# A change to a kernel

A Trainium2 kernel in Tile. Each change is traced through the code before it is run; then its result is given, and at the end why.

## The inputs

From the reference program:

~~~python
D_MODEL = 1024
BATCH = 1
SEQ = 512
DEPTH = 2
ATTN_HEADS_PER_GROUP = 8
ATTN_HEAD_DIM = 128
ATTN_WINDOWS = (128, 512, 2048)
ATTN_DILATIONS = (1, 4, 16)
N_ATTN_GROUPS = 3
ATTN_BLOCK = 128
ROPE_THETA = 500000.0
ROPE_DIM = ATTN_HEAD_DIM // 4
ATTN_QKV_WIDTH = N_ATTN_GROUPS * 3 * ATTN_HEADS_PER_GROUP * ATTN_HEAD_DIM
ATTN_OUT_WIDTH = ATTN_HEADS_PER_GROUP * ATTN_HEAD_DIM
SSM_EXPAND = 2
SSM_D_INNER = SSM_EXPAND * D_MODEL
SSM_HEAD_DIM = 64
SSM_HEADS = SSM_D_INNER // SSM_HEAD_DIM
SSM_STATE = 128
SSM_GROUPS = 8
SSM_CONV = 4
SSM_CHUNK = 128
SSM_CONV_DIM = SSM_D_INNER + 2 * SSM_GROUPS * SSM_STATE
SSM_IN_WIDTH = SSM_D_INNER + SSM_CONV_DIM + SSM_HEADS
D_FF = 2816
FFN_CONV = 3
NORM_EPS = 1e-5
kernel_name = "hybrid_dilated_attn_mamba2_convffn"
_drawn_inputs = setup_inputs
def setup_inputs(seed: int = 0) -> dict:
    key = jax.random.key(seed)
    ks = jax.random.split(key, 20)
    n_attn = (DEPTH + 1) // 2
    n_ssm = DEPTH // 2
    f32 = jnp.float32
    def nrm(k, shape, scale):
        return jax.random.normal(k, shape, dtype=f32) * scale
    u = jax.random.uniform(ks[7], (n_ssm, SSM_HEADS), dtype=f32)
    dt0 = jnp.exp(u * (math.log(0.1) - math.log(0.001)) + math.log(0.001))
    dt0 = jnp.maximum(dt0, 1e-4)
    dt_bias = dt0 + jnp.log(-jnp.expm1(-dt0))
    a_log = jnp.log(jax.random.uniform(ks[8], (n_ssm, SSM_HEADS), dtype=f32, minval=1.0, maxval=16.0))
    return {
        "x": nrm(ks[0], (BATCH, SEQ, D_MODEL), 1.0),
        "mix_norm_w": 1.0 + nrm(ks[1], (DEPTH, D_MODEL), 0.02),
        "attn_w_qkv": nrm(ks[2], (n_attn, D_MODEL, ATTN_QKV_WIDTH), D_MODEL ** -0.5),
        "attn_w_o": nrm(ks[3], (n_attn, ATTN_OUT_WIDTH, D_MODEL), ATTN_OUT_WIDTH ** -0.5),
        "ssm_w_in": nrm(ks[4], (n_ssm, D_MODEL, SSM_IN_WIDTH), D_MODEL ** -0.5),
        "ssm_conv_w": nrm(ks[5], (n_ssm, SSM_CONV, SSM_CONV_DIM), SSM_CONV ** -0.5),
        "ssm_conv_b": nrm(ks[6], (n_ssm, SSM_CONV_DIM), 0.01),
        "ssm_dt_bias": dt_bias,
        "ssm_a_log": a_log,
        "ssm_d": 1.0 + nrm(ks[9], (n_ssm, SSM_HEADS), 0.1),
        "ssm_norm_w": 1.0 + nrm(ks[10], (n_ssm, SSM_D_INNER), 0.02),
        "ssm_w_out": nrm(ks[11], (n_ssm, SSM_D_INNER, D_MODEL), SSM_D_INNER ** -0.5),
        "ffn_norm_w": 1.0 + nrm(ks[12], (DEPTH, D_MODEL), 0.02),
        "ffn_w_up": nrm(ks[13], (DEPTH, D_MODEL, 2 * D_FF), D_MODEL ** -0.5),
        "ffn_conv_w": nrm(ks[14], (DEPTH, FFN_CONV, 2 * D_FF), FFN_CONV ** -0.5),
        "ffn_conv_b": nrm(ks[15], (DEPTH, 2 * D_FF), 0.01),
        "ffn_w_down": nrm(ks[16], (DEPTH, D_FF, D_MODEL), D_FF ** -0.5),
        "final_norm_w": 1.0 + nrm(ks[17], (D_MODEL,), 0.02),
    }
def setup_inputs(seed=0):
    import zlib
    import numpy as np
    out = dict(_drawn_inputs(seed))
    spreads = {}
    factors = {'ssm_conv_b': 5.482, 'ssm_norm_w': 4.131, 'ffn_conv_b': 5.106, 'final_norm_w': 2.876}
    for name, (base, spread) in spreads.items():
        noise = np.random.default_rng([zlib.crc32(name.encode()), seed]).standard_normal(out[name].shape)
        drawn = base * np.exp(spread * noise) if base else spread * noise
        out[name] = __import__('jax').numpy.asarray(drawn.astype(out[name].dtype))
    for name, factor in factors.items():
        out[name] = (out[name] * factor).astype(out[name].dtype)
    return out
~~~

## The kernel

This version passes the check below.

~~~python
import math
from contextlib import ExitStack
import numpy as np
import concourse.bass as bass
import concourse.tile as tile
from concourse import mybir
from concourse._compat import with_exitstack
F32 = mybir.dt.float32
F32R = mybir.dt.float32r
AF = mybir.ActivationFunctionType
ALU = mybir.AluOpType
P = 128
S = 512
D = 1024
KD = D // P
DFF = 2816
NFF = DFF // P
NH = 8
NG = 3
DIL = 4
HD = 128
ROPE = 32
THETA = 500000.0
NSH = 32
NSG = 8
NCH = S // P
EPS = 1e-5
NEG = -1e30
FF_PARTS = ((0, 8), (8, 8), (16, 6))
C_MIX = 0
C_FFN = C_MIX + 2 * KD
C_FIN = C_FFN + 2 * KD
C_GN = C_FIN + KD
C_SCW = C_GN + 16
C_SCB = C_SCW + 32 * 4
C_FCW = C_SCB + 32
C_FCB = C_FCW + 2 * 44 * 3
C_DSK = C_FCB + 2 * 44
C_DTB = C_DSK + 16
C_ALG = C_DTB + NSH
C_END = C_ALG + NSH
SWAP = [(i + 16) % 32 for i in range(32)]
@with_exitstack
def trunk(ctx: ExitStack, tc: tile.TileContext, A, out):
    nc = tc.nc
    V, SC, G, T = nc.vector, nc.scalar, nc.gpsimd, nc.tensor
    dma = nc.sync.dma_start
    cp = ctx.enter_context(tc.tile_pool(name="cp", bufs=1))
    wr = ctx.enter_context(tc.tile_pool(name="wr", bufs=3))
    wh = ctx.enter_context(tc.tile_pool(name="wh", bufs=5))
    k2 = ctx.enter_context(tc.tile_pool(name="k2", bufs=2))
    sm = ctx.enter_context(tc.tile_pool(name="sm", bufs=4))
    ps = ctx.enter_context(tc.tile_pool(name="ps", bufs=3, space=bass.MemoryType.PSUM))
    att = tc.tile_pool(name="att", bufs=2)
    s3 = att.__enter__()
    def mm_bank(name):
        return ps.tile([P, 512], F32, tag="mm", name=name, bufs=3)
    def aux_bank(name):
        return ps.tile([P, 512], F32, tag="aux", name=name, bufs=3)
    def side_bank(name):
        return ps.tile([P, 512], F32, tag="side", name=name, bufs=2)
    def t2(name, tag, bufs, pool=k2, dtype=F32):
        return pool.tile([P, 512], dtype, tag=tag, name=name, bufs=bufs)
    def high_low(name):
        return t2(f"{name}h", "hl", 16, dtype=F32R), t2(f"{name}l", "hl", 16, dtype=F32R)
    par = cp.tile([P, C_END], F32, tag="par", name="par")
    ident = cp.tile([P, P], F32, tag="ident", name="ident")
    tri = cp.tile([P, P], F32, tag="tri", name="tri")
    ones = cp.tile([P, P], F32, tag="ones", name="ones")
    mhalf = cp.tile([P, 4], F32, tag="mhalf", name="mhalf")
    rcol = cp.tile([P, 4], F32, tag="rcol", name="rcol")
    xh = [cp.tile([P, S], F32R, tag=f"xh{k}", name=f"xh{k}") for k in range(KD)]
    xl = [cp.tile([P, S], F32R, tag=f"xl{k}", name=f"xl{k}") for k in range(KD)]
    rbc = cp.tile([P, S], F32, tag="rbc", name="rbc")
    cp.tile([P, 48], F32, tag="gap", name="gap")
    k2.tile([P, 16], F32, tag="gap2", name="gap2", bufs=1)
    dma(par[:, :C_FFN], A["par"][:, :C_FFN])
    V.memset(ones, 1.0)
    V.memset(mhalf, -0.5)
    SC.copy(rcol, mhalf)
    def col(c):
        return par[:, c : c + 1]
    def load_unit(src, name, n=1024, pieces=1, low=V, at=0):
        raw = wr.tile([P, 1024], F32, tag="raw", name=f"raw_{name}")
        hi, lo = (wh.tile([P, 1088], F32R, tag=t, name=f"{t}_{name}")[:, at : at + 1024] for t in ("hi", "lo"))
        for i in range(pieces):
            s = slice(i * n // pieces, (i + 1) * n // pieces)
            dma(raw[:, s], src[:, s])
            if i < pieces - 1:
                V.tensor_copy(hi[:, s], raw[:, s])
            else:
                SC.copy(hi[:, s], raw[:, s])
            low.tensor_tensor(lo[:, s], raw[:, s], hi.bitcast(F32)[:, s], op=ALU.subtract)
        return hi, lo
    def in_turns(ap):
        return ap.rearrange("p (a b f) -> p b a f", b=4, f=4)
    def long_product(dst, w, x, first, last):
        T.matmul(in_turns(dst), w, in_turns(x), start=first, stop=last)
    def mm3(dst, hi, lo, at, rh, rl, first, last):
        w_h = hi[:, at * P : (at + 1) * P]
        w_l = lo[:, at * P : (at + 1) * P]
        long_product(dst, w_h, rh, first, False)
        long_product(dst, w_h, rl, False, False)
        long_product(dst, w_l, rh, False, last)
    early = {}
    def project(src, name, low=V):
        if name in early:
            return early.pop(name)
        hi, lo = load_unit(src, name, low=low)
        t = mm_bank(name)
        for k in range(KD):
            mm3(t, hi, lo, k, xh[k], xl[k], k == 0, k == KD - 1)
        return t
    def norm_and_project(ssum, srcs):
        units = [(load_unit(src, name), mm_bank(name), name) for src, name in srcs]
        def part(i, ks):
            (hi, lo), t, _ = units[i]
            for k in ks:
                mm3(t, hi, lo, k, xh[k], xl[k], k == 0, k == KD - 1)
        with tc.manual_schedule(engines={mybir.EngineType.PE}):
            part(0, range(KD - 1))
            part(1, range(KD - 1))
            part(0, [KD - 1])
            part(1, [KD - 1])
            inv_rms(ssum, D, rcol)
            part(2, range(5))
            p = along_free(rcol, "rb")
            SC.copy(rbc, p)
            part(2, range(5, KD))
        for _, t, name in units:
            early[name] = t
    def prep(k, src, c_w, ssum):
        split(k, src, c_w)
        square(k, src, ssum)
    def split(k, src, c_w):
        SC.activation(xh[k], src, AF.Copy, scale=col(c_w + k))
        V.scalar_tensor_tensor(
            xl[k], src, col(c_w + k), xh[k].bitcast(F32), op0=ALU.mult, op1=ALU.subtract
        )
    def square(k, src, ssum, add=G):
        if k == 0:
            SC.activation(ssum, src, AF.Square)
        else:
            sq = t2("sq", "sq", 2)[:, : src.shape[-1]]
            SC.activation(sq, src, AF.Square)
            add.tensor_tensor(ssum, ssum, sq, op=ALU.add)
    def inv_rms(ssum, n, r, more=None):
        p = aux_bank("ss")
        cn = r.shape[-1]
        parts = [ssum] if more is None else [ssum, more]
        for i, part in enumerate(parts):
            for j in range(cn):
                T.matmul(
                    p[:, j : j + 1], part[:, j * P : (j + 1) * P], ones[:, 0:1], start=i == 0 and j == 0,
                    stop=i == len(parts) - 1 and j == cn - 1, skip_group_check=True,
                )
        ms = sm.tile([P, 4], F32, tag="ms", name="ms")
        V.tensor_scalar(ms[:, :cn], p[:, 0:cn], 1.0 / n, EPS, op0=ALU.mult, op1=ALU.add)
        G.tensor_tensor(r, ms[:, :cn], mhalf[:, :cn], op=ALU.pow)
    def along_free(r, name):
        p = aux_bank(name)
        for j in range(r.shape[-1]):
            T.matmul(
                p[:, j * P : (j + 1) * P], r[:, j : j + 1].to_broadcast([P, P]), ident,
                start=True, stop=True,
            )
        return p
    def down(n, load, ms, operand, kn, done, width=512, depth=1):
        held = []
        def finish():
            m, p, hi, lo, at = held.pop(0)
            mm3(p, hi, lo, at + kn - 1, *operand(kn - 1), kn == 1, True)
            done(m, p)
        for m in ms:
            hi, lo, at = load(m)
            p = mm_bank(f"{n}{m}")[:, :width]
            for c in range(kn - 1):
                mm3(p, hi, lo, at + c, *operand(c), c == 0, False)
            if len(held) == depth:
                finish()
            held.append((m, p, hi, lo, at))
        while held:
            finish()
    vt = {}
    def v_steps(g, half, pieces=1):
        state = {}
        n = f"v{g}{half}"
        def load(u):
            if u not in state:
                state[u] = load_unit(A["wv"][((g - 1) * 2 + half) * 4 + u], f"{n}{u}", pieces=pieces, at=32)
            return state[u]
        def step(u):
            if u == 0:
                state["p"] = [mm_bank(f"{n}{j}") for j in range(3)] + [aux_bank(f"{n}3")]
            hi, lo = load(u)
            for j in range(4):
                js = slice(j * P, (j + 1) * P)
                for b in range(2):
                    k = 2 * u + b
                    bs = slice(b * 512, (b + 1) * 512)
                    p = state["p"][j]
                    long_product(p, xh[k][:, js], hi[:, bs], k == 0, False)
                    long_product(p, xl[k][:, js], hi[:, bs], False, False)
                    long_product(p, xh[k][:, js], lo[:, bs], False, k == KD - 1)
            if u == 3:
                tiles = []
                for j in range(4):
                    v = t2(f"{n}_{j}", "v", 12, s3)
                    SC.activation(v, state["p"][j], AF.Copy, scale=rcol[:, j : j + 1])
                    tiles.append(v)
                vt[g, half] = tiles
        return load, [lambda u=u: step(u) for u in range(4)]
    ssum = t2("ssum", "ssum", 2)
    xps = []
    load, first = v_steps(1, 0, 2)
    warm = side_bank("warm")
    for _ in range(8):
        T.matmul(warm[:, 0:P], ones, ones, start=True, stop=True)
    with tc.manual_schedule(engines={mybir.EngineType.SP}):
        for k in range(KD):
            xp = t2(f"xp{k}", "v", 12, s3)
            dma(xp, A["xp"][k])
            split(k, xp, C_MIX)
            xps.append(xp)
            if k % 2 == 0:
                load(k // 2)
            elif k < 7:
                first[k // 2]()
        dma(ident, A["ident"])
        dma(par[:, C_FFN:], A["par"][:, C_FFN:])
    for k, xp in enumerate(xps):
        square(k, xp, ssum, V)
    inv_rms(ssum, D, rcol)
    first[3]()
    rb = along_free(rcol, "rb")
    SC.copy(rbc, rb)
    cr = t2("cr", "cr", 1, s3)
    sr = t2("sr", "sr", 1, s3)
    dma(cr, A["ropec"])
    dma(sr[0:ROPE, :], A["ropes"])
    mask = s3.tile([P, 512], F32, tag="mask", name="mask", bufs=1)
    dma(mask, A["mask"])
    V.tensor_tensor(cr, cr, rbc, op=ALU.mult)
    V.tensor_tensor(sr[0:ROPE, :], sr[0:ROPE, :], rbc[0:ROPE, :], op=ALU.mult)
    dma(tri, A["tri"])
    for f in v_steps(2, 0)[1]:
        f()
    qk, v0 = {}, {}
    def in_blocks(ap):
        return ap.rearrange("p (n r l) -> p r n l", n=4, r=DIL)
    def by_residue(ap):
        return ap.rearrange("p (r n l) -> p r n l", n=4, r=DIL)
    def qk_step(h, g, c):
        n = f"qk{h}{g}{c}"
        p = project(A["wqk"][h * 7 + 2 * g + c], n)
        t = t2(n, "qk", 10, s3)
        at, of = (in_blocks, by_residue) if g == 0 else ((lambda ap: ap),) * 2
        V.tensor_tensor(at(t), of(p), of(cr), op=ALU.mult)
        rot = t2("rot" + n, "rot", 2, s3)
        R = slice(0, ROPE)
        V.stream_shuffle(rot[R, :], p[R, :], SWAP)
        G.tensor_tensor(rot[R, :], rot[R, :], sr[R, :], op=ALU.mult)
        G.tensor_tensor(at(t)[R], at(t)[R], of(rot)[R], op=ALU.add)
        qk[h, g, c] = t
    def v0_step(h):
        n = f"v0{h}"
        p = project(A["wqk"][h * 7 + 6], n)
        t = t2("t" + n, "vt", 1, s3)
        V.tensor_tensor(in_blocks(t), by_residue(p), by_residue(rbc), op=ALU.mult)
        pv = aux_bank("pv")
        for j in range(4):
            T.transpose(pv[:, j * P : (j + 1) * P], t[:, j * P : (j + 1) * P], ident)
        v0[h] = t2(n, "v0", 2, s3)
        SC.copy(v0[h], pv)
    def qk_steps(h):
        steps = [lambda g=g, c=c: qk_step(h, g, c) for g in range(NG) for c in range(2)]
        return steps + [lambda: v0_step(h)]
    scale = HD ** -0.5
    oh, ol = [], []
    def attend(h):
        q, kk = ([qk[h, g, c] for g in range(NG)] for c in range(2))
        half = h // 4
        es = slice(h % 4 * P, (h % 4 + 1) * P)
        prs, pts = {}, {}
        own = sm.tile([P, 3, 2, 4], F32, tag="own", name="own", bufs=2)
        oth = sm.tile([P, 2, 2, 4], F32, tag="oth", name="oth", bufs=2)
        neg = sm.tile([P, 2, 4], F32, tag="neg", name="neg", bufs=2)
        def scores(i0):
            for i in (i0, i0 + 1):
                sc = side_bank("sc")
                ii = slice(i * P, (i + 1) * P)
                k0 = P if i == 0 else 0
                T.matmul(sc[:, k0:256], q[0][:, ii], kk[0][:, i * P - P + k0 : (i + 1) * P], start=True, stop=True)
                T.matmul(sc[:, 256:384], q[1][:, ii], kk[1][:, ii], start=True, stop=True)
                T.matmul(sc[:, 384:512], q[2][:, ii], kk[2][:, ii], start=True, stop=True)
                pr = t2("pr", "pr", 7, s3)
                prs[i] = pr
                for w, cs in enumerate((slice(k0, 256), slice(256, 512))):
                    V.tensor_tensor_reduce(
                        out=pr[:, cs], in0=sc[:, cs], in1=mask[:, cs], scale=1.0, scalar=NEG * 2,
                        op0=ALU.add, op1=ALU.max, accum_out=own[:, w, 0, i : i + 1],
                    )
                V.tensor_scalar(neg[:, :, i], own[:, 0:2, 0, i], -scale, None, op0=ALU.mult)
                for w, cs in enumerate((slice(k0, 256), slice(256, 512))):
                    SC.activation(
                        pr[:, cs], pr[:, cs], AF.Exp, bias=neg[:, w, i : i + 1], scale=scale,
                        accum_out=own[:, w, 1, i : i + 1],
                    )
        def join():
            V.tensor_copy(own[:, 2], own[:, 0])
            for a in range(4):
                for b in range(4):
                    V.tensor_copy(oth[32 * b : 32 * b + 32, :, :, a], own[32 * a : 32 * a + 32, 1:3, :, b])
            w = sm.tile([P, 5, 2, 4], F32, tag="join", name="join", bufs=2)
            top, ex, f = w[:, 0], w[:, 1:3], w[:, 3]
            V.tensor_tensor(top, own[:, 0:2, 0], oth[:, :, 0], op=ALU.max)
            V.tensor_tensor(ex[:, 0], own[:, 0:2, 0], top, op=ALU.subtract)
            V.tensor_tensor(ex[:, 1], oth[:, :, 0], top, op=ALU.subtract)
            SC.activation(ex, ex, AF.Exp, scale=scale)
            V.tensor_tensor(f, own[:, 0:2, 1], ex[:, 0], op=ALU.mult)
            V.tensor_tensor(top, oth[:, :, 1], ex[:, 1], op=ALU.mult)
            V.tensor_tensor(f, f, top, op=ALU.add)
            V.reciprocal(f, f)
            V.tensor_tensor(w[:, 4], ex[:, 0], f, op=ALU.mult)
            return w[:, 4]
        def by_key(i):
            k0 = P if i == 0 else 0
            pr = prs[i]
            for w, cs in enumerate((slice(k0, 256), slice(256, 512))):
                V.tensor_scalar(pr[:, cs], pr[:, cs], share[:, w, i : i + 1], None, op0=ALU.mult)
            pp = aux_bank("pp")
            for b in range(k0 // P, 4):
                T.transpose(pp[:, b * P : (b + 1) * P], pr[:, b * P : (b + 1) * P], ident)
            pt = t2("pt", "pt", 4, s3)
            SC.copy(pt[:, k0:], pp[:, k0:])
            pts[i] = pt
        def values(i):
            ii = slice(i * P, (i + 1) * P)
            for b in range(max(i - 1, 0), i + 1):
                T.matmul(
                    po[:, ii], v0[h][:, b * P : (b + 1) * P], pts[i][:, (b - i + 1) * P : (b - i + 2) * P],
                    start=b == max(i - 1, 0), stop=b == i,
                )
            for g in (1, 2):
                T.matmul(
                    pg[:, ii], vt[g, half][i][:, es],
                    pts[i][:, (g + 1) * P : (g + 2) * P], start=g == 1, stop=g == 2,
                )
        scores(0)
        yield
        scores(2)
        yield
        share = join()
        yield
        by_key(0)
        by_key(1)
        yield
        po, pg = aux_bank(f"po{h}"), aux_bank(f"pg{h}")
        values(0)
        by_key(2)
        values(1)
        by_key(3)
        yield
        values(2)
        values(3)
        o = t2(f"o{h}", "o", 1, s3)
        SC.copy(in_blocks(o), by_residue(pg))
        V.tensor_tensor(o, o, po, op=ALU.add)
        o_h, o_l = high_low(f"o{h}")
        SC.copy(o_h, o)
        V.tensor_tensor(o_l, o, o_h.bitcast(F32), op=ALU.subtract)
        oh.append(o_h)
        ol.append(o_l)
    def weave(core, stages, fill):
        cost = [getattr(f, "products", 24) for f in fill]
        done = 0
        for i in range(stages):
            next(core, None)
            while done < len(fill) and sum(cost[:done]) * stages < sum(cost) * (i + 1):
                fill[done]()
                done += 1
    wo_held = {}
    def wo_first(m):
        hi, lo = load_unit(A["wo"][m], f"wo{m}")
        p = mm_bank(f"wo{m}") if m < 3 or m > 4 else (aux_bank, side_bank)[m - 3](f"wo{m}")
        for h in range(NH - 1):
            mm3(p, hi, lo, h, oh[h], ol[h], h == 0, False)
        wo_held[m] = (hi, lo, p)
    for f in qk_steps(0):
        f()
    for h in range(NH):
        if h < NH - 1:
            fill = qk_steps(h + 1)
            if h == NH - 2:
                fill.pop()
        else:
            fill = qk_steps(h)[-1:] + [lambda m=m: wo_first(m) for m in range(4)]
        with ExitStack() as last:
            if h == NH - 1:
                last.enter_context(tc.manual_schedule(engines={mybir.EngineType.PE}))
            weave(attend(h), DIL + 2, fill)
            if h == NH - 1:
                wo_first(4)
        if h == 3:
            for f in v_steps(1, 1)[1] + v_steps(2, 1)[1]:
                f()
    att.__exit__(None, None, None)
    lp = ctx.enter_context(tc.tile_pool(name="lp", bufs=1, reuse_waits="tile"))
    xr = [lp.tile([P, S], F32, tag=f"xr{k}", name=f"xr{k}") for k in range(KD)]
    for k in range(KD):
        dma(xr[k], A["xt"][k])
    def natural(ap):
        return ap.rearrange("p (n l r) -> p n r l", n=4, r=DIL)
    ssum = t2("ssum1", "ssum", 2)
    for m in range(KD):
        if m not in wo_held:
            wo_first(m)
        hi, lo, p = wo_held[m]
        mm3(p, hi, lo, NH - 1, oh[-1], ol[-1], False, True)
        V.tensor_tensor(
            natural(xr[m]), natural(xr[m]), p.rearrange("p (n r l) -> p n r l", n=4, r=DIL),
            op=ALU.add
        )
        prep(m, xr[m], C_FFN, ssum)
    def conv(dst, src, c_w, c_b, taps):
        SC.activation(dst, src, AF.Identity, bias=col(c_b), scale=col(c_w + taps - 1))
        for j in range(1, taps):
            V.scalar_tensor_tensor(
                dst[:, j:], src[:, : S - j], col(c_w + taps - 1 - j), dst[:, j:],
                op0=ALU.mult, op1=ALU.add,
            )
    def ffn(layer, done):
        for part, (c0, cn) in enumerate(FF_PARTS):
            gh, gl = [], []
            for c in range(c0, c0 + cn):
                ab = []
                for gu in range(2):
                    i = 2 * c + gu
                    n = f"u{layer}_{i}"
                    p = project(A["wup"][layer * 44 + i], n)
                    us = t2("us" + n, "us", 3, lp)
                    V.tensor_tensor(us, p, rbc, op=ALU.mult)
                    a = t2("a" + n, "a", 13, lp)
                    conv(a, us, C_FCW + (layer * 44 + i) * 3, C_FCB + layer * 44 + i, 3)
                    ab.append(a)
                SC.activation(ab[0], ab[0], AF.Silu)
                G.tensor_tensor(ab[1], ab[0], ab[1], op=ALU.mult)
                g_h, g_l = high_low(f"g{c}")
                SC.copy(g_h, ab[1])
                G.tensor_tensor(g_l, ab[1], g_h.bitcast(F32), op=ALU.subtract)
                gh.append(g_h)
                gl.append(g_l)
            n = cn * P
            def load(m):
                i = (layer * len(FF_PARTS) + part) * KD + m
                return (*load_unit(A["wdn"][i][:, :n], f"wd{i}", n), 0)
            def add(m, p):
                V.tensor_tensor(xr[m], xr[m], p, op=ALU.add)
                if part == len(FF_PARTS) - 1:
                    done(m)
            if layer == 1 and part == len(FF_PARTS) - 1:
                finish(load, lambda c: (gh[c], gl[c]), cn)
                return
            down(f"wd{layer}{part}", load, range(KD), lambda c: (gh[c], gl[c]), cn, add)
    def up_first(layer):
        return [(A["wup"][layer * 44 + i], f"u{layer}_{i}") for i in range(3)]
    norm_and_project(ssum, up_first(0))
    ssum_a = t2("ssum2", "ssum", 2)
    ffn(0, lambda m: prep(m, xr[m], C_MIX + KD, ssum_a))
    norm_and_project(ssum_a, [(A["wdt"], "wdt"), (A["win"][0], "xs00"), (A["win"][2], "b0")])
    def b3(ap, n):
        return ap.unsqueeze(3).to_broadcast([ap.shape[0], ap.shape[1], ap.shape[2], n])
    c3 = lambda ap: ap.rearrange("p (c h) -> p c h", c=NCH)
    def cst(name):
        return lp.tile([P, P], F32, tag=name, name=name)
    dtt, adt, acs, dec, cdec = (cst(n) for n in ("dtt", "adt", "acs", "dec", "cdec"))
    rows = tc.dram_tile([NSH, S], F32, name="rows")
    dt3, dec3, cd3 = c3(dtt), c3(dec), c3(cdec)
    def decay_rates():
        p = project(A["wdt"], "wdt")
        draw = t2("draw", "us", 3, lp)
        V.tensor_tensor(draw[0:NSH, :], p[0:NSH, :], rbc[0:NSH, :], op=ALU.mult)
        pd = aux_bank("pd")
        for j in range(NCH):
            T.transpose(pd[:, j * NSH : (j + 1) * NSH], draw[0:NSH, j * P : (j + 1) * P], ident[0:NSH, 0:NSH])
        yield
        w = [t2("dtw", "tmp", 2, lp) for _ in range(2)]
        z, e, s1, sq1 = (w[0][:, i * P : (i + 1) * P] for i in range(4))
        po1, alg = (w[1][:, i * P : (i + 1) * P] for i in range(2))
        V.tensor_tensor(
            c3(z), c3(pd[:, 0:P]), par[:, C_DTB : C_DTB + NSH].unsqueeze(1).to_broadcast([P, NCH, NSH]),
            op=ALU.add,
        )
        V.scalar_tensor_tensor(e, z, -1.0, z, op0=ALU.mult, op1=ALU.max)
        SC.activation(e, e, AF.Exp, scale=-1.0)
        V.tensor_scalar(s1, e, 2.0, None, op0=ALU.add)
        V.reciprocal(s1, s1)
        V.tensor_tensor(s1, s1, e, op=ALU.mult)
        V.tensor_tensor(sq1, s1, s1, op=ALU.mult)
        V.tensor_scalar(po1, sq1, 1.0 / 17, None, op0=ALU.mult)
        for i in range(7, 0, -1):
            V.scalar_tensor_tensor(po1, po1, 1.0 / (2 * i + 1), sq1, op0=ALU.add, op1=ALU.mult)
        V.scalar_tensor_tensor(po1, po1, 1.0, s1, op0=ALU.add, op1=ALU.mult)
        V.tensor_scalar(z, z, 0.0, None, op0=ALU.max)
        V.scalar_tensor_tensor(dtt, po1, 2.0, z, op0=ALU.mult, op1=ALU.add)
        SC.activation(alg[:, 0:NSH], par[:, C_ALG : C_ALG + NSH], AF.Exp)
        V.scalar_tensor_tensor(
            c3(adt), c3(dtt), -1.0, alg[:, 0:NSH].unsqueeze(1).to_broadcast([P, NCH, NSH]),
            op0=ALU.mult, op1=ALU.mult,
        )
        yield
        pa = aux_bank("pa")
        T.matmul(pa[:, 0:P], tri, adt, start=True, stop=True)
        T.matmul(pa[:, P : 2 * P], ones, adt, start=True, stop=True)
        V.tensor_copy(acs, pa[:, 0:P])
        V.tensor_tensor(dec, pa[:, P : 2 * P], acs, op=ALU.subtract)
        SC.activation(dec, dec, AF.Exp)
        SC.activation(cdec, pa[:, P : 2 * P], AF.Exp)
        pr_ = aux_bank("prow")
        for c in range(NCH):
            T.matmul(pr_[0:NSH, c * P : (c + 1) * P], adt[:, c * NSH : (c + 1) * NSH], tri, start=True, stop=True)
        ar = t2("ar", "us", 3, lp)
        V.tensor_copy(ar[0:NSH, :], pr_[0:NSH, :])
        dma(rows, ar[0:NSH, :])
    def ssm_tile(i, c_conv, name):
        p = project(A["win"][i], name, V if c_conv is not None else G)
        us = t2("us" + name, *(("a", 13) if c_conv is None else ("us", 3)), lp)
        V.tensor_tensor(us, p, rbc, op=ALU.mult)
        if c_conv is None:
            SC.activation(us, us, AF.Silu)
            return us
        a = t2("a" + name, "a", 13, lp)
        conv(a, us, C_SCW + c_conv * 4, C_SCB + c_conv, 4)
        SC.activation(a, a, AF.Silu)
        return a
    def project_group(g, d):
        i = 6 * g
        return [
            lambda: d.update(x0=ssm_tile(i, 2 * g, f"xs{g}0")),
            lambda: d.update(b=ssm_tile(i + 2, 16 + g, f"b{g}")),
            lambda: d.update(c=ssm_tile(i + 3, 24 + g, f"c{g}")),
            lambda: d.update(x1=ssm_tile(i + 1, 2 * g + 1, f"xs{g}1")),
            lambda: d.update(z0=ssm_tile(i + 4, None, f"z{g}0")),
            lambda: d.update(z1=ssm_tile(i + 5, None, f"z{g}1")),
        ]
    two = lambda ap: ap.rearrange("p (h e) -> p h e", h=2)
    v4 = lambda ap, n=NCH: ap.rearrange("p (c h e) -> p c h e", c=n, h=2)
    def scan_group(g, d, ys):
        bt, ct, xs = d["b"], d["c"], (d["x0"], d["x1"])
        heads = [slice(4 * g + 2 * x, 4 * g + 2 * x + 2) for x in range(2)]
        xdt, xdd, prev, ee, lm = [], [], [], [], []
        def by_token(x):
            px = aux_bank("px")
            for c in range(NCH):
                T.transpose(px[:, c * P : (c + 1) * P], xs[x][:, c * P : (c + 1) * P], ident)
            t, u = t2("xdt", "xdt", 2, lp), t2("xdd", "tmp", 2, lp)
            V.tensor_tensor(v4(t), v4(px), b3(dt3[:, :, heads[x]], 64), op=ALU.mult)
            G.tensor_tensor(
                v4(u[:, 0:384], 3), v4(t[:, 0:384], 3), b3(dec3[:, 0:3, heads[x]], 64), op=ALU.mult
            )
            xdt.append(t)
            xdd.append(u)
        def states(x):
            pst = aux_bank("pst")
            for c in range(3):
                cs = slice(c * P, (c + 1) * P)
                T.matmul(pst[:, cs], btok[:, cs], xdd[x][:, cs], start=True, stop=True)
            t = t2("prev", "prev", 1, lp)
            SC.copy(t[:, 0:P], pst[:, 0:P])
            for c in range(1, 3):
                now, was = slice(c * P, (c + 1) * P), slice((c - 1) * P, c * P)
                V.tensor_tensor(
                    two(t[:, now]), two(t[:, was]),
                    cd3[:, c, heads[x]].unsqueeze(2).to_broadcast([P, 2, 64]), op=ALU.mult,
                )
                V.tensor_tensor(t[:, now], t[:, now], pst[:, now], op=ALU.add)
            prev.append(t)
        def decays(x):
            e_ = t2("ee", "ee", 2, lp)
            for hp in range(2):
                h = heads[x].start + hp
                t = t2("lm", "lm", 5, lp)
                dma(t, rows[h : h + 1, :].to_broadcast([P, S]))
                half = slice(hp * 64, (hp + 1) * 64)
                SC.activation(e_[half, P:512], t[half, P:512], AF.Exp)
                for c in range(NCH):
                    cs = slice(c * P, (c + 1) * P)
                    V.tensor_scalar(
                        t[:, cs], t[:, cs], acs[:, c * NSH + h : c * NSH + h + 1], 0.0,
                        op0=ALU.subtract, op1=ALU.min,
                    )
                SC.activation(t, t, AF.Exp)
                G.tensor_tensor(t, t, cb, op=ALU.mult)
                lm.append(t)
            ee.append(e_)
        def outputs(x):
            py, pf = side_bank("py"), side_bank("pf")
            with tc.manual_schedule(engines={mybir.EngineType.PE}):
                for c in range(NCH):
                    cs = slice(c * P, (c + 1) * P)
                    for hp in (1, 0):
                        T.matmul(
                            py[hp * 64 : (hp + 1) * 64, cs],
                            xdt[x][:, c * P + hp * 64 : c * P + (hp + 1) * 64], lm[2 * x + hp][:, cs],
                            start=True, stop=True,
                        )
                for c in reversed(range(1, NCH)):
                    T.matmul(
                        pf[:, c * P : (c + 1) * P], prev[x][:, (c - 1) * P : c * P],
                        ct[:, c * P : (c + 1) * P], start=True, stop=True,
                    )
            yt = t2("yt", "yt", 2, lp)
            V.tensor_tensor(ee[x][:, P:512], ee[x][:, P:512], pf[:, P:512], op=ALU.mult)
            V.scalar_tensor_tensor(
                yt, xs[x], col(C_DSK + 2 * g + x), py, op0=ALU.mult, op1=ALU.add
            )
            V.tensor_tensor(yt[:, P:512], yt[:, P:512], ee[x][:, P:512], op=ALU.add)
            V.tensor_tensor(yt, yt, d[f"z{x}"], op=ALU.mult)
            sq = t2("gsq", "sq", 2)
            SC.activation(sq, yt, AF.Square)
            return yt, sq
        by_token(0)
        pb = aux_bank("pb")
        for c in range(3):
            T.transpose(pb[:, c * P : (c + 1) * P], bt[:, c * P : (c + 1) * P], ident)
        btok = t2("btok", "btok", 1, lp)
        SC.copy(btok[:, 0:384], pb[:, 0:384])
        pc = aux_bank("pc")
        for c in range(NCH):
            cs = slice(c * P, (c + 1) * P)
            T.matmul(pc[:, cs], bt[:, cs], ct[:, cs], start=True, stop=True)
        cb = t2("cb", "cb", 2, lp)
        V.tensor_tensor(
            cb.rearrange("p (c i) -> p c i", c=NCH), pc.rearrange("p (c i) -> p c i", c=NCH),
            tri.unsqueeze(1).to_broadcast([P, NCH, P]), op=ALU.mult,
        )
        yield
        decays(0)
        states(0)
        by_token(1)
        yield
        y0, sq0 = outputs(0)
        decays(1)
        states(1)
        yield
        y1, sq1 = outputs(1)
        V.tensor_tensor(sq0, sq0, sq1, op=ALU.add)
        yield
        rg = sm.tile([P, 4], F32, tag="rg", name="rg")
        inv_rms(sq0, 2 * P, rg)
        yield
        prg = along_free(rg, "prg")
        for x, y in enumerate((y0, y1)):
            V.scalar_tensor_tensor(y, y, col(C_GN + 2 * g + x), prg, op0=ALU.mult, op1=ALU.mult)
            ys.append(high_low(f"y{g}{x}"))
            SC.copy(ys[-1][0], y)
        for y, (y_h, y_l) in zip((y0, y1), ys[-2:]):
            V.tensor_tensor(y_l, y, y_h.bitcast(F32), op=ALU.subtract)
    ssum_b = t2("ssum3", "ssum", 2)
    def write_groups(gs, ys):
        units = {}
        def load(i):
            if i not in units:
                units[i] = [load_unit(A["wso"][2 * g + i], f"wso{g}{i}") for g in gs]
        def step(m):
            i, at = divmod(m, 4)
            load(i)
            p = mm_bank(f"wso{gs[0]}{m}")
            n = 2 * len(gs)
            for c in range(n):
                hi, lo = units[i][c // 2]
                mm3(p, hi, lo, at * 2 + c % 2, *ys[2 * gs[0] + c], c == 0, c == n - 1)
            V.tensor_tensor(xr[m], xr[m], p, op=ALU.add)
        def timed(m):
            f = lambda: step(m)
            f.products = 6 * len(gs)
            return f
        return load, [timed(m) for m in range(KD)]
    ys = []
    tiles = [{} for _ in range(NSG)]
    ahead = [project_group(g, tiles[g]) for g in range(NSG)]
    w01, w23, w4, w56 = (write_groups(gs, ys)[1] for gs in ([0, 1], [2, 3], [4], [5, 6]))
    writes = [[], [], w01[:4], w01[4:], w23[:4], w23[4:], w4]
    def groups():
        weave(decay_rates(), 3, ahead[0])
        for g in range(NSG - 1):
            a, w = ahead[g + 1], writes[g]
            if g == NSG - 2:
                a = a[:4]
            n = -(-len(w) // len(a))
            fill = []
            for i, f in enumerate(a):
                fill += [f] + w[i * n : (i + 1) * n]
            weave(scan_group(g, tiles[g], ys), 6, fill)
    def last_group():
        scan = scan_group(NSG - 1, tiles[NSG - 1], ys)
        weave(scan, 3, ahead[NSG - 1][4:] + w56[:4])
        load7, w7 = write_groups([7], ys)
        next(scan)
        w56[4]()
        w56[5]()
        next(scan)
        w56[6]()
        load7(0)
        units = []
        def unit(i):
            name = f"u1_{i}"
            units.append((
                load_unit(A["wup"][44 + i], name), side_bank(name) if i in (1, 2) else mm_bank(name), name
            ))
        def part(i, *ks):
            (hi, lo), t, _ = units[i]
            for k in ks:
                mm3(t, hi, lo, k, xh[k], xl[k], k == 0, k == KD - 1)
        def row(m):
            w7[m]()
            SC.activation(xh[m], xr[m], AF.Copy, scale=col(C_FFN + KD + m))
            if m:
                low(m - 1)
            square(m, xr[m], ssum_b)
        def low(m):
            V.scalar_tensor_tensor(
                xl[m], xr[m], col(C_FFN + KD + m), xh[m].bitcast(F32), op0=ALU.mult, op1=ALU.subtract
            )
        with tc.manual_schedule(engines={mybir.EngineType.DVE, mybir.EngineType.Activation}):
            next(scan, None)
            w56[7]()
            row(0)
            unit(0)
            row(1)
            load7(1)
            row(2)
            row(3)
            unit(1)
            part(0, 0)
            row(4)
            part(0, 1)
            part(1, 0)
            row(5)
            unit(2)
            part(0, 2)
            part(1, 1)
            row(6)
            part(0, 3)
            part(1, 2)
            part(2, 0, 1)
            row(7)
            low(7)
            part(0, 4)
            part(1, 3)
            part(2, 2)
            unit(3)
            part(1, 4)
            part(2, 3, 4)
            for k in range(5, KD):
                for i in range(3):
                    part(i, k)
        inv_rms(ssum_b, D, rcol)
        part(3, *range(4))
        p = along_free(rcol, "rb")
        SC.copy(rbc, p)
        part(3, *range(4, KD))
        for _, t, name in units:
            early[name] = t
    with tc.manual_schedule(engines={mybir.EngineType.PE}):
        groups()
        last_group()
    def finish(load, operand, cn):
        for hf in range(2):
            ts = slice(hf * 256, (hf + 1) * 256)
            ssum = t2(f"ssum4{hf}", "ssum", 2)[:, 0:256]
            last = {}
            def add(m, p):
                x = xr[m][:, ts]
                V.tensor_tensor(x, x, p, op=ALU.add)
                if m < KD - 1:
                    square(m, x, ssum)
                else:
                    last["sq"] = t2("sq", "sq", 2)[:, 0:256]
                    SC.activation(last["sq"], x, AF.Square)
                w = t2(f"xw{m}", "a", 13, lp)[:, 0:256]
                SC.activation(w, x, AF.Copy, scale=col(C_FIN + m))
                last[m] = w
            down(f"wz{hf}", load, range(KD), lambda c: [t[:, ts] for t in operand(c)], cn, add, 256, 2 - hf)
            rc = sm.tile([P, 2], F32, tag="rc", name="rc", bufs=2)
            inv_rms(ssum, D, rc, last["sq"])
            p = along_free(rc, "rb")[:, 0:256]
            SC.copy(rbc[:, ts], p)
            for k in range(0, KD, 2):
                ot = t2("ot", "hl", 16)
                for i in range(2):
                    o = ot[:, i * 256 : (i + 1) * 256]
                    if k + i in (1, 4, 7):
                        G.tensor_tensor(o, last[k + i], rbc[:, ts], op=ALU.mult)
                    else:
                        V.tensor_tensor(o, last[k + i], p, op=ALU.mult)
                queue = nc.sync if k % 4 == 0 else nc.scalar
                queue.dma_start(out[k : k + 2, :, ts].rearrange("k p t -> p k t"), ot.rearrange("p (k t) -> p k t", k=2))
    ffn(1, None)
def _constants():
    f = np.float32
    t = (np.arange(S).reshape(P, DIL).T).reshape(-1)
    half = ROPE // 2
    inv = (f(THETA) ** (-np.arange(0, ROPE, 2, dtype=f) / f(ROPE))).astype(f)
    ang = (t.astype(f)[:, None] * inv[None, :]).astype(f)
    c, s = np.cos(ang).T.astype(f), np.sin(ang).T.astype(f)
    ropec = np.ones((P, S), f)
    ropec[:half], ropec[half:ROPE] = c, c
    ropes = np.concatenate([-s, s], 0).astype(f)
    l = np.arange(P)
    here = l % 32 * DIL + l // 32
    mask = np.full((P, 512), NEG, f)
    for b in range(2):
        d = here[:, None] - (here[None, :] + (b - 1) * P)
        mask[:, b * P : (b + 1) * P][(d >= 0) & (d <= 128)] = 0
    d = l[:, None] - l[None, :]
    mask[:, 256:384][d >= 0] = 0
    mask[:, 384:512][(d >= 0) & (d % 4 == 0)] = 0
    tri = (l[:, None] <= l[None, :]).astype(f)
    return {
        "ropec": ropec, "ropes": ropes, "mask": mask, "ident": np.eye(P, dtype=f),
        "tri": tri,
    }
def _cols(a):
    return np.asarray(a).reshape(-1, P).T
def _layout(i):
    a = {k: np.asarray(v) for k, v in i.items()}
    f = np.float32
    xt = a["x"].reshape(S, D).T
    xp = xt.reshape(D, P, DIL).transpose(0, 2, 1).reshape(KD, P, S)
    w = {"xt": xt.reshape(KD, P, S), "xp": xp}
    qkv = a["attn_w_qkv"][0].reshape(KD, P, NG, 3, NH, HD)
    qk = qkv[:, :, :, :2].transpose(4, 2, 3, 1, 0, 5).reshape(NH, 6, P, D)
    v0 = qkv[:, :, 0, 2].transpose(2, 1, 0, 3).reshape(NH, 1, P, D)
    w["wqk"] = np.concatenate([qk, v0], 1).reshape(56, P, D)
    w["wv"] = (
        qkv[:, :, 1:, 2].reshape(4, 2, P, 2, 2, 512).transpose(3, 4, 0, 2, 1, 5).reshape(16, P, D)
    )
    w["wo"] = a["attn_w_o"][0].reshape(NH, P, KD, P).transpose(2, 1, 0, 3).reshape(KD, P, D)
    w["wup"] = (
        a["ffn_w_up"].reshape(2, KD, P, 2, NFF, P).transpose(0, 4, 3, 2, 1, 5).reshape(88, P, D)
    )
    dn = a["ffn_w_down"].reshape(2, NFF, P, KD, P)
    wdn = np.zeros((2, len(FF_PARTS), KD, P, 8, P), f)
    for part, (c0, cn) in enumerate(FF_PARTS):
        wdn[:, part, :, :, :cn] = dn[:, c0 : c0 + cn].transpose(0, 3, 2, 1, 4)
    w["wdn"] = wdn.reshape(-1, P, 1024)
    win = a["ssm_w_in"][0]
    tiles = win[:, : 48 * P].reshape(KD, P, 48, P).transpose(2, 1, 0, 3).reshape(48, P, D)
    order = []
    for g in range(NSG):
        order += [16 + 2 * g, 17 + 2 * g, 32 + g, 40 + g, 2 * g, 2 * g + 1]
    w["win"] = tiles[order]
    wdt = np.zeros((KD, P, P), f)
    wdt[:, :, :NSH] = win[:, 48 * P :].reshape(KD, P, NSH)
    w["wdt"] = wdt.transpose(1, 0, 2).reshape(P, D)
    w["wso"] = (
        a["ssm_w_out"][0].reshape(NSG, 2, P, 2, 4, P).transpose(0, 3, 2, 4, 1, 5).reshape(16, P, D)
    )
    par = np.zeros((P, C_END), f)
    par[:, C_MIX:C_FFN] = _cols(a["mix_norm_w"])
    par[:, C_FFN:C_FIN] = _cols(a["ffn_norm_w"])
    par[:, C_FIN:C_GN] = _cols(a["final_norm_w"])
    par[:, C_GN:C_SCW] = _cols(a["ssm_norm_w"])
    par[:, C_SCW:C_SCB] = a["ssm_conv_w"][0].reshape(4, 32, P).transpose(2, 1, 0).reshape(P, -1)
    par[:, C_SCB:C_FCW] = _cols(a["ssm_conv_b"])
    fo = lambda t: t.reshape(t.shape[:-1] + (2, NFF, P))
    par[:, C_FCW:C_FCB] = fo(a["ffn_conv_w"]).transpose(4, 0, 3, 2, 1).reshape(P, -1)
    par[:, C_FCB:C_DSK] = fo(a["ffn_conv_b"]).transpose(3, 0, 2, 1).reshape(P, -1)
    par[:, C_DSK:C_DTB] = _cols(np.repeat(a["ssm_d"][0], 64))
    par[:, C_DTB:C_ALG] = a["ssm_dt_bias"]
    par[:, C_ALG:C_END] = a["ssm_a_log"]
    w["par"] = par
    return w
def kernel(**inputs):
    import concourse.bacc as bacc
    from concourse.bass_utils import run_bass_kernel_spmd
    arrays = {**_layout(inputs), **_constants()}
    nc = bacc.Bacc("TRN2", target_bir_lowering=False, num_devices=1, dynamic_dma_scratch_size=1024)
    feed, aps = {}, {}
    for name, a in arrays.items():
        a = np.ascontiguousarray(a)
        feed[f"in_{name}"] = a
        aps[name] = nc.dram_tensor(f"in_{name}", a.shape, mybir.dt.from_np(a.dtype), kind="ExternalInput").ap()
    out = nc.dram_tensor("out", (KD, P, S), F32, kind="ExternalOutput").ap()
    with tile.TileContext(nc, schedule_with_timeline_sim=True) as tc:
        trunk(tc, aps, out)
    r = run_bass_kernel_spmd(nc, [feed], core_ids=[0])
    return np.ascontiguousarray(np.asarray(r.results[0]["out"]).reshape(D, S).T).reshape(1, S, D)
~~~

## The check

Each version is built for the chip and then run in the instruction-level simulator with its race detector on. The run must end, and the outputs must be finite and agree with the reference within bounds. A version can fail by a data race, a semaphore race, a deadlock, NaN or inf, wrong values, a read of memory that it has not written, or a refusal by the build. The simulator fills memory that was never written with NaN and refuses most reads of bytes that still belong to an earlier tile. Tile gives a tile its slot at its first write; tiles of one tag take their slots in the order in which the code first writes them, while other ready work may be reordered; a deadlock over slots is found when the kernel is built.

## Change 1, to the kernel above

~~~diff
--- before.py
+++ after.py
@@ -144,8 +144,8 @@
             sq = t2("sq", "sq", 2)[:, : src.shape[-1]]
             SC.activation(sq, src, AF.Square)
             add.tensor_tensor(ssum, ssum, sq, op=ALU.add)
-    def inv_rms(ssum, n, r, more=None):
-        p = aux_bank("ss")
+    def inv_rms(ssum, n, r, more=None, bank=aux_bank):
+        p = bank("ss")
         cn = r.shape[-1]
         parts = [ssum] if more is None else [ssum, more]
         for i, part in enumerate(parts):
@@ -157,8 +157,8 @@
         ms = sm.tile([P, 4], F32, tag="ms", name="ms")
         V.tensor_scalar(ms[:, :cn], p[:, 0:cn], 1.0 / n, EPS, op0=ALU.mult, op1=ALU.add)
         G.tensor_tensor(r, ms[:, :cn], mhalf[:, :cn], op=ALU.pow)
-    def along_free(r, name):
-        p = aux_bank(name)
+    def along_free(r, name, bank=aux_bank):
+        p = bank(name)
         for j in range(r.shape[-1]):
             T.matmul(
                 p[:, j * P : (j + 1) * P], r[:, j : j + 1].to_broadcast([P, P]), ident,
@@ -371,12 +371,12 @@
         V.tensor_tensor(o_l, o, o_h.bitcast(F32), op=ALU.subtract)
         oh.append(o_h)
         ol.append(o_l)
-    def weave(core, stages, fill):
+    def weave(core, shares, fill):
         cost = [getattr(f, "products", 24) for f in fill]
         done = 0
-        for i in range(stages):
+        for i in range(len(shares)):
             next(core, None)
-            while done < len(fill) and sum(cost[:done]) * stages < sum(cost) * (i + 1):
+            while done < len(fill) and sum(cost[:done]) * sum(shares) < sum(cost) * sum(shares[: i + 1]):
                 fill[done]()
                 done += 1
     wo_held = {}
@@ -394,13 +394,16 @@
             if h == NH - 2:
                 fill.pop()
         else:
-            fill = qk_steps(h)[-1:] + [lambda m=m: wo_first(m) for m in range(4)]
-        with ExitStack() as last:
+            fill = qk_steps(h)[-1:] + [lambda m=m: wo_first(m) for m in range(3)]
+        core = attend(h)
+        weave(core, [1] * (DIL + 1), fill if h == NH - 1 else fill[:-1])
+        with tc.manual_schedule(engines={mybir.EngineType.PE}):
+            next(core, None)
             if h == NH - 1:
-                last.enter_context(tc.manual_schedule(engines={mybir.EngineType.PE}))
-            weave(attend(h), DIL + 2, fill)
-            if h == NH - 1:
+                wo_first(3)
                 wo_first(4)
+        if h < NH - 1:
+            fill[-1]()
         if h == 3:
             for f in v_steps(1, 1)[1] + v_steps(2, 1)[1]:
                 f()
@@ -647,9 +650,9 @@
         V.tensor_tensor(sq0, sq0, sq1, op=ALU.add)
         yield
         rg = sm.tile([P, 4], F32, tag="rg", name="rg")
-        inv_rms(sq0, 2 * P, rg)
-        yield
-        prg = along_free(rg, "prg")
+        inv_rms(sq0, 2 * P, rg, bank=side_bank)
+        yield
+        prg = along_free(rg, "prg", side_bank)
         for x, y in enumerate((y0, y1)):
             V.scalar_tensor_tensor(y, y, col(C_GN + 2 * g + x), prg, op0=ALU.mult, op1=ALU.mult)
             ys.append(high_low(f"y{g}{x}"))
@@ -671,6 +674,8 @@
                 hi, lo = units[i][c // 2]
                 mm3(p, hi, lo, at * 2 + c % 2, *ys[2 * gs[0] + c], c == 0, c == n - 1)
             V.tensor_tensor(xr[m], xr[m], p, op=ALU.add)
+            if gs[-1] == NSG - 1:
+                prep(m, xr[m], C_FFN + KD, ssum_b)
         def timed(m):
             f = lambda: step(m)
             f.products = 6 * len(gs)
@@ -680,27 +685,47 @@
     tiles = [{} for _ in range(NSG)]
     ahead = [project_group(g, tiles[g]) for g in range(NSG)]
     w01, w23, w4, w56 = (write_groups(gs, ys)[1] for gs in ([0, 1], [2, 3], [4], [5, 6]))
-    writes = [[], [], w01[:4], w01[4:], w23[:4], w23[4:], w4]
+    writes = [[], [], w01[:4], w01[4:], w23[:4], w23[4:], w4[:4]]
+    scans = []
+    def behind(g):
+        scans.append(scan_group(g, tiles[g], ys))
+        for i in range(4):
+            next(scans[g])
+            if g and i < 2:
+                next(scans[g - 1], None)
+            yield
     def groups():
-        weave(decay_rates(), 3, ahead[0])
+        decays = decay_rates()
+        next(decays)
+        for i, f in enumerate(ahead[0]):
+            f()
+            if i == 1:
+                next(decays)
         for g in range(NSG - 1):
             a, w = ahead[g + 1], writes[g]
-            if g == NSG - 2:
-                a = a[:4]
-            n = -(-len(w) // len(a))
-            fill = []
-            for i, f in enumerate(a):
-                fill += [f] + w[i * n : (i + 1) * n]
-            weave(scan_group(g, tiles[g], ys), 6, fill)
+            if g == 0:
+                sums = lambda: next(decays, None)
+                sums.products = 0
+                fill = [a[0], sums, *a[1:]]
+            elif g == NSG - 2:
+                fill = [a[0], a[1], w[0], w[1], a[2], w[2], w[3], a[3]]
+            else:
+                fill = a[:3]
+                n = -(-len(w) // 3)
+                for i, f in enumerate(a[3:]):
+                    fill = fill + w[i * n : (i + 1) * n] + [f]
+            weave(behind(g), (17, 24, 21, 38), fill)
     def last_group():
-        scan = scan_group(NSG - 1, tiles[NSG - 1], ys)
-        weave(scan, 3, ahead[NSG - 1][4:] + w56[:4])
+        z0, z1 = ahead[NSG - 1][4:]
+        core = behind(NSG - 1)
+        for fill in ([z0, w4[4]], [z1, w4[5]], [w4[6], w4[7], w56[0]], w56[1:5]):
+            next(core)
+            for f in fill:
+                f()
+        scan = scans[-1]
         load7, w7 = write_groups([7], ys)
         next(scan)
-        w56[4]()
         w56[5]()
-        next(scan)
-        w56[6]()
         load7(0)
         units = []
         def unit(i):
@@ -709,52 +734,35 @@
                 load_unit(A["wup"][44 + i], name), side_bank(name) if i in (1, 2) else mm_bank(name), name
             ))
         def part(i, *ks):
+            if i == len(units):
+                unit(i)
             (hi, lo), t, _ = units[i]
             for k in ks:
                 mm3(t, hi, lo, k, xh[k], xl[k], k == 0, k == KD - 1)
-        def row(m):
-            w7[m]()
-            SC.activation(xh[m], xr[m], AF.Copy, scale=col(C_FFN + KD + m))
-            if m:
-                low(m - 1)
-            square(m, xr[m], ssum_b)
-        def low(m):
-            V.scalar_tensor_tensor(
-                xl[m], xr[m], col(C_FFN + KD + m), xh[m].bitcast(F32), op0=ALU.mult, op1=ALU.subtract
-            )
         with tc.manual_schedule(engines={mybir.EngineType.DVE, mybir.EngineType.Activation}):
             next(scan, None)
+            w56[6]()
             w56[7]()
-            row(0)
             unit(0)
-            row(1)
             load7(1)
-            row(2)
-            row(3)
-            unit(1)
-            part(0, 0)
-            row(4)
-            part(0, 1)
-            part(1, 0)
-            row(5)
-            unit(2)
-            part(0, 2)
-            part(1, 1)
-            row(6)
-            part(0, 3)
-            part(1, 2)
-            part(2, 0, 1)
-            row(7)
-            low(7)
-            part(0, 4)
-            part(1, 3)
-            part(2, 2)
-            unit(3)
-            part(1, 4)
-            part(2, 3, 4)
-            for k in range(5, KD):
-                for i in range(3):
-                    part(i, k)
+        for m in range(5):
+            w7[m]()
+        part(0, 0)
+        w7[5]()
+        part(0, 1)
+        part(1, 0)
+        w7[6]()
+        part(0, 2)
+        part(1, 1)
+        part(2, 0)
+        w7[7]()
+        for k in range(3, KD + 2):
+            for i in range(3):
+                if k - i < 5:
+                    part(i, k - i)
+        for k in range(5, KD):
+            for i in range(3):
+                part(i, k)
         inv_rms(ssum_b, D, rcol)
         part(3, *range(4))
         p = along_free(rcol, "rb")
~~~

### Trace

1. Hunks in order.
   - `inv_rms` and `along_free` gain a `bank` argument (PSUM tags aux or side).
   - `weave` takes a tuple of shares in place of a stage count.
   - The attention loop runs five of `attend`'s six stages in `weave`. The last stage runs under manual PE order, then `wo_first(3)` and `wo_first(4)` when h is 7, else `fill[-1]()`.
   - `scan_group`'s `rg` sums move from aux to side banks.
   - `write_groups` calls `prep` on `xh[m]`, `xl[m]`, `ssum_b` for group 7.
   - `groups` is rebuilt on a new generator `behind(g)`, which overlaps scan g with the tail of scan g-1. `decay_rates` is stepped by hand, its last stage being the fill item `sums`.
   - `last_group` is reordered, `row` and `low` go, and `part` creates units on demand.

2. Bank arguments. `aux_bank` is defined above both helpers, so the defaults bind. `side` has two slots. At `inv_rms(sq0, 2 * P, rg, bank=side_bank)` the earlier holders are `py` and `pf` of `outputs(1)`, whose last readers are V operations already written in program order. V reads PSUM for `ms`, G reads only SBUF (`ms`, `mhalf`), and `prg` is the one PSUM input of its V instruction. Closed.

3. Attention. `attend` has five yields, so `[1] * (DIL + 1)` is five trips and the separate `next(core, None)` runs the tail with `values(2)`, `values(3)`, `o_h`. For h = 0 the fill has seven items, six woven and one after. For h = 6 `v0_step` is popped, so six remain, five woven and one after. For h = 7 the fill is `v0_step(7)` and `wo_first(0..2)`. `v0[7]` is written in trip 0, before `values(0)` in trip 4. `wo_first` reads `oh[0..6]`, all appended. `wo_first(3)` takes an aux bank beside `po` and `pg`: three of three. Closed.

4. Does `weave` still run every fill item? On the last trip the condition is `sum(cost[:done]) * 100 < sum(cost) * 100`, true until the nonzero costs are spent. `sums.products = 0` is second in its list, not last, so it is not stranded. Closed.

5. Pipelined tiles. `behind(g)` runs stage 5 of scan g-1 after stage 1 of g, and stage 6 after stage 2 of g. The `yt` tag has two slots: `y0`, `y1` of g-1 are last read in stage 6, at i = 1, and new `yt` tiles come in stage 3, at i = 2. `sq0` of g-1 is read in stage 5 at i = 0, and a new `gsq` comes at i = 2. `prev` and `btok` have their last reads inside stages 3 and 4. Closed.

6. Are `ys` present when the writes need them? For g = 2 the fill is a0 a1 a2 w0 w1 a3 w2 w3 a4 a5, at costs 24 and 12, total 192. `w0` has prefix 72. Trip 0 allows up to 32.6 and trip 1 up to 78.7, so `w0` comes in trip 1, after stage 6 of scan 1 appended `ys[2:4]`. For `last_group`, `w56[0]` is in the third list, after scan 6 ended in the second `next(core)`. The `hl` tag then holds at most groups 4 to 7, four tiles each: 16 of 16. Closed.

7. Now the hand-stepped `decay_rates`. Its stages are unchanged:
   - stage 1: `p = project(A["wdt"], "wdt")`, transposes into `pd`, yield;
   - stage 2: `dtt` and `adt`, yield;
   - stage 3: `pa`, `V.tensor_copy(acs, pa[:, 0:P])`, `V.tensor_tensor(dec, pa[:, P : 2 * P], acs, ...)`, `SC.activation(dec, dec, AF.Exp)`, `cdec`, and the DMA to `rows`.

   In the old code `weave(decay_rates(), 3, ahead[0])` gave three nexts, so all three stages were written before any scan. In the new code `next(decays)` is stage 1, and `if i == 1: next(decays)` is stage 2. No third `next` stands before the loop over g; stage 3 lives only in `sums = lambda: next(decays, None)`.

8. When does `sums` run relative to scan 0? `weave(behind(0), (17, 24, 21, 38), fill)` starts trip 0 with `next(core, None)`. That enters `behind(0)`, appends scan 0 and does `next(scans[0])`, which runs `scan_group` to its first yield. Only then does the while loop start: done = 0 gives 0 < 2448, so `a[0]` runs; done = 1 gives 2400 < 2448, so `sums` runs; done = 2 runs `a[1]`. So `sums` is in trip 0 but after stage 1 of scan 0.

9. What does stage 1 of scan 0 read? It opens with `by_token(0)`. The V product reads `dt3`, written in stage 2, which is fine. Next is `G.tensor_tensor(v4(u[:, 0:384], 3), v4(t[:, 0:384], 3), b3(dec3[:, 0:3, heads[x]], 64), op=ALU.mult)`, where `dec3` is `c3(dec)`. Who has written `dec` by then? `cst("dec")` is a fresh tile of its own tag in `lp`, with no memset or earlier write. Its only writers are the two stage 3 lines, traced later. Heads 0 and 1 over three chunks are read, for 128 partitions.

10. Could scheduling rescue it? Dependencies follow traced accesses, and here the read is traced before the write. That gives a write-after-read edge, keeping the write of `dec` behind the read. On every schedule the G instruction reads bytes of a tile that has no earlier write. The other stage 3 products survive: `cdec` is first read in `states(0)`, `acs` and `rows` in `decays(0)`, all in stage 2 of scan 0 (trip 1), after `sums`.

11. Remaining places. `pd` is read in stage 2, after `ahead[0][0]` and `[1]`, whose projections use mm banks; closed. In `last_group`, `part(0, 0)` finds `unit(0)`, while `part(1, 0)`, `part(2, 0)` and `part(3, ...)` each meet `i == len(units)`. The loop for k from 3 to 9 with `k - i < 5` gives unit 0 chunks 3 and 4, unit 1 chunks 2 to 4, unit 2 chunks 1 to 4; the last loop adds 5 to 7. Each unit gets 0 to 7 once, in order. `xh[m]` is rewritten by `prep` only after all projections. Closed.

12. Weighing. One fault stands, certain on every schedule: the first G product of scan 0 takes `dec` before stage 3 writes it. The forecast is a read of unwritten memory, met at that instruction. A NaN in `xdd`, carried through `states` to the outputs, would only be its consequence.

Verdict before the run: it reads memory that it has not written, or goes out of bounds (chance of passing: 3 in 100).

### Result

The version read memory that it had not written, or went out of bounds.

~~~text
RuntimeError: Attempt to read data for sbuf tensor dec_6853 (id: 911) accessed memory that's potentially conflicting with
  - qk621_3299 (line 63, id: 438)
~~~

## Trying a fix

Steps 8 and 9 found this fault. `dec_6853` (id 911) is the unwritten `dec` read by the first G product; `qk621_3299` (id 438) is the attention tile whose bytes lay there. The fill item `sums` cannot precede `behind(0)`'s first `next`, so stage 3 moves into the `ahead[0]` loop.

~~~diff
--- before.py
+++ after.py
@@ -700,13 +700,9 @@
         for i, f in enumerate(ahead[0]):
             f()
-            if i == 1:
-                next(decays)
+            if i in (1, 3):
+                next(decays, None)
         for g in range(NSG - 1):
             a, w = ahead[g + 1], writes[g]
-            if g == 0:
-                sums = lambda: next(decays, None)
-                sums.products = 0
-                fill = [a[0], sums, *a[1:]]
-            elif g == NSG - 2:
+            if g == NSG - 2:
                 fill = [a[0], a[1], w[0], w[1], a[2], w[2], w[3], a[3]]
             else:
~~~

Stage 3 now follows `ahead[0][3]`, so `dec`, `cdec`, `acs` and `rows` are all written before scan 0 reads any of them. The default in `next` absorbs the generator's end. Group 0 falls into the else branch, where an empty `w` gives n = 0 and all six projections in order. The aux banks `pd`, `pa` and `prow` are used as before the change. A second fault in the pipelined scans, hidden so far, is the remaining risk. Chance of passing: 86 in 100.

The patched version passed the check.

The run confirms that the order closes the fault and that the rest of the change meets the check; the patched version was not run on a chip. The patch cures the fault: `dec` is now written before it is read. It gives up the placing of stage 3 inside the fill of scan 0, restoring the old positions among `ahead[0]`. No hunk was tested alone, and no second place needs the same repair.

## Why change 1 failed

The rule that decides the case is that, outside loops, Tile by itself orders a read behind a write only when the write is traced first. It comes from the code's order and the message. Before the change, three stages of `decay_rates` were stepped inside `ahead[0]`, ahead of every scan.

A chip would be harmed as well. The product would scale `xdt` into `xdd` by whatever bytes lie there, and `states` carries that into the result; not run.

The trace in hindsight. The forecast was right. Steps 8, 9 and 10 decided it, and the result bears them out.

Step 5 holds: `btok` is last read by `states(1)` in stage 3, and `prev` by `outputs(1)` in stage 4.

The product costs in step 8 recount: they sum to 144, and 17 times 144 is 2448. The patched version shows that the rest of the change, side banks and overlapped scans included, meets the check when taken together.

To carry over. When a generator's stages are stepped by hand or moved into a fill list, check for each tile a stage writes that the stage is traced before the first reader, counting that `weave` advances its core before any fill item.
